# A change to a kernel

A Trainium2 kernel in Tile for eight cores. Each change is traced through the code before it is run; then its result is given, and at the end why.

## The inputs

From the reference program:

~~~python
D_MODEL = 1024
BATCH = 1
SEQ = 512
DEPTH = 1
HEAD_DIM = 64
D_MIX = D_MODEL
D_MIX_A = D_MIX // 2
D_MIX_B = D_MIX - D_MIX_A
N_HEADS_A = D_MIX_A // HEAD_DIM
DIFF_QK_DIM = HEAD_DIM // 2
N_HEADS_B = D_MIX_B // HEAD_DIM
GQA_GROUP = 4
N_KV_B = N_HEADS_B // GQA_GROUP
D_FF = ((8 * D_MODEL // 3 + 127) // 128) * 128
GRID_W = 64
ROPE_THETA = 10000.0
ROPE_AXIS_DIM = HEAD_DIM // 2
N_BUCKETS = 32
MAX_DISTANCE = 128
Q_BLOCK = 128
EPS = 1e-6
COLS_QA = N_HEADS_A * 2 * DIFF_QK_DIM
COLS_KA = N_HEADS_A * 2 * DIFF_QK_DIM
COLS_VA = N_HEADS_A * HEAD_DIM
COLS_QB = N_HEADS_B * HEAD_DIM
COLS_KB = N_KV_B * HEAD_DIM
COLS_VB = N_KV_B * HEAD_DIM
D_IN_PROJ = COLS_QA + COLS_KA + COLS_VA + COLS_QB + COLS_KB + COLS_VB
kernel_name = "hybrid_diffattn_gqa_axialrope_macaron"
_first_inputs = setup_float32
_narrow_inputs = setup_float32
~~~

The reference program's inputs, by name, type and shape, before any split over the cores:

~~~text
x: bfloat16 [1, 512, 1024]
ffn1_norm: bfloat16 [1, 1024]
ffn1_w_gate: bfloat16 [1, 1024, 2816]
ffn1_w_up: bfloat16 [1, 1024, 2816]
ffn1_w_down: bfloat16 [1, 2816, 1024]
mix_norm: bfloat16 [1, 1024]
w_in: bfloat16 [1, 1024, 2304]
lambda_q1: bfloat16 [1, 32]
lambda_k1: bfloat16 [1, 32]
lambda_q2: bfloat16 [1, 32]
lambda_k2: bfloat16 [1, 32]
diff_subln: bfloat16 [1, 64]
q_norm: bfloat16 [1, 64]
k_norm: bfloat16 [1, 64]
rel_bias: bfloat16 [32, 8]
w_out: bfloat16 [1, 1024, 1024]
ffn2_norm: bfloat16 [1, 1024]
ffn2_w_gate: bfloat16 [1, 1024, 2816]
ffn2_w_up: bfloat16 [1, 1024, 2816]
ffn2_w_down: bfloat16 [1, 2816, 1024]
final_norm: bfloat16 [1024]
~~~

## The kernel

This version passes the check below.

~~~python
import math
from contextlib import ExitStack
import numpy as np
import ml_dtypes
import concourse.bass as bass
from concourse import mybir
F32 = mybir.dt.float32
BF = mybir.dt.bfloat16
HF = mybir.dt.float16
AF = mybir.ActivationFunctionType
OP = mybir.AluOpType
AX = mybir.AxisListType
EPS = 1e-6
def input_shard_spec():
    return {
        "x": (None, "core_a", None),
        "ffn1_w_gate": (None, None, ("core_b", "hbm")),
        "ffn1_w_up": (None, None, ("core_b", "hbm")),
        "ffn1_w_down": (None, ("core_b", "hbm"), None),
        "ffn2_w_gate": (None, None, ("core_b", "hbm")),
        "ffn2_w_up": (None, None, ("core_b", "hbm")),
        "ffn2_w_down": (None, ("core_b", "hbm"), None),
        "rel_bias": (None, ("core_a", "core_b", "hbm")),
    }
def _consts():
    bf, hf = ml_dtypes.bfloat16, np.float16
    c = {}
    ident = np.eye(128)
    blk = np.zeros((128, 128))
    blk[:64, :64] = 1
    blk[64:, 64:] = 1
    sel2 = np.zeros((128, 4, 128))
    for R in range(8):
        for q in range(16):
            for h in range(4):
                sel2[R * 16 + q, h, (R // 4) * 64 + q * 4 + h] = 1
    c["cb"] = np.concatenate([blk, ident[::-1]], axis=1).astype(bf)
    c["cs"] = sel2.reshape(128, 512).astype(bf)
    rot = np.zeros((128, 128))
    for i in range(0, 128, 2):
        rot[i + 1, i] = -1.0
        rot[i, i + 1] = 1.0
    pos = np.arange(512)
    inv = 10000.0 ** (-np.arange(0, 32, 2, dtype=np.float32) / 32)
    ang = np.concatenate([(pos // 64)[:, None] * inv, (pos % 64)[:, None] * inv], axis=1)
    ang = np.repeat(ang, 2, axis=1).T
    sel1 = np.zeros((128, 32))
    for R in range(8):
        for q in range(16):
            sel1[R * 16 + q, (R // 4) * 16 + q] = 1
    c["csel"] = sel1.astype(hf)
    c["cf"] = np.concatenate([rot, np.concatenate([np.cos(ang)] * 2), np.concatenate([np.sin(ang)] * 2)], axis=1).astype(hf)
    rel = 511 - np.arange(1024)
    n = np.abs(rel)
    nf = np.maximum(n, 1).astype(np.float32)
    large = 8 + (np.log(nf / np.float32(8)) / np.float32(math.log(16)) * np.float32(8)).astype(np.int32)
    large = np.minimum(large, 15)
    bk = np.where(rel > 0, 16, 0) + np.where(n < 8, n, large)
    c["coh"] = (bk.reshape(128, 8)[:, :, None] == np.arange(32)).astype(bf)
    c["cpair"] = np.kron(np.eye(32), np.ones((4, 4))).astype(np.float32)
    return c
def kernel(tc, ins, outs):
    with tc.manual_schedule():
        _body(tc, ins, outs)
ORDER = """
pB x1g0 lam qk x1g7 x1g5 kz0 kz1 x1g2 S20 x1g1 qr TP01 x1g3 S00 M20 x1g6 sqB prot t1 S10 M00 E20 S31 pV M10 E00 x1g4
t2 E10 M31 pssB S30 t3 rB S21 DA31 vT S01 TA20 M21 TA00 XA20 TP31 qkB XA00 TA31 M30 pvt E21 S11 kBT TP11 M01 vb SB1
E30 TA21 M11 DA01 SB0 TA10 XA31 MB1 DA11 TQ0 TA01 XA10 MB0 SB3 DB1 XA01 TA11 MB3 TA30 DB0 XA11 SB2 AA0 MB2 XA30 DB3
TQ1 TB0 O10 AA1 XA21 RR0 RA0 DB2 AA3 CA0 O11 TB1 EB0 OA0 AA2 RR1 RA1 QA0 TQ3 O13 CA1 EB1 OA1 TB3 RR3 RA3 AB0 QA1 O12 TQ2 CA3
EB3 RR2 RA2 TB2 OA3 AB1 rA1 CA2 RB0 AB3 QA3 Y1 RB1 EB2 OA2 nA1 Y0 QA2 OB0 RB3 OB1 AB2 nA0 OB3 OT1 rA3 RB2 OT0
OX1 nA3 OX0 nA2 OB2 OT3 OT2 OX3 OX2
"""
def _body(tc, ins, outs):
    nc = tc.nc
    out = outs[0]
    V, A, T, G, SP = nc.vector, nc.scalar, nc.tensor, nc.gpsimd, nc.sync
    cst = _consts()
    with ExitStack() as es:
        wp = es.enter_context(tc.sbuf_pool(name="wp", bufs=1))
        sb = es.enter_context(tc.sbuf_pool(name="sb", bufs=1))
        wk = es.enter_context(tc.sbuf_pool(name="wk", bufs=4))
        ps = es.enter_context(tc.psum_pool(name="ps", bufs=1))
        def bank(shape, dtype=F32, name="bank"):
            return ps.tile(shape, dtype, tag="bank", bufs=6, name=name)
        def aux(shape, dtype=F32, name="aux"):
            return ps.tile(shape, dtype, tag="aux", bufs=2, name=name)
        def sync_dep(inst, on):
            tc.add_manual_dep(inst.ins, on.ins.name,
                              mybir.DependencyInfo(mybir.DependencyClass.Sync, mybir.DependencyReason.DATA), reason="pace")
        def const(name, dt, eng, after=None):
            arr = cst[name]
            d = nc.inline_tensor(arr, name=name)
            tl = sb.tile(list(arr.shape), dt, name=name)
            i = eng.dma_start(out=tl[:], in_=d[:])
            if after is not None:
                sync_dep(i, after)
            return tl
        A.preload_act_table_set("natural_log_exp_and_others")
        wz = sb.tile([128, 512], BF, name="wz")
        V.memset(wz[:], 0.0)
        grow = sb.tile([24, 128], BF, name="grow")
        G.dma_start(out=grow[0:8, :], in_=ins["ffn1_norm"][0].rearrange("(c p) -> c p", p=128))
        ident = sb.tile([128, 128], BF, name="ident")
        G.memset(ident[:], 0.0)
        G.affine_select(out=ident[:], in_=ident[:], compare_op=OP.not_equal, fill=1.0, base=0,
                        pattern=[[-1, 128]], channel_multiplier=1)
        rb = sb.tile([128, 1, 32], BF, name="rb")
        G.dma_start(out=rb[:, 0, :], in_=bass.AP(ins["rel_bias"], 0, [[0, 128], [1, 32]]))
        G.dma_start(out=grow[8:16, :], in_=ins["mix_norm"][0].rearrange("(c p) -> c p", p=128))
        G.dma_start(out=grow[16:24, :], in_=ins["ffn2_norm"][0].rearrange("(c p) -> c p", p=128))
        xt = [sb.tile([128, 1024], BF, name=f"x{t}") for t in range(2)]
        def load_x(h):
            for t in range(2):
                SP.dma_start(out=xt[t][:, h * 512:(h + 1) * 512], in_=ins["x"][0, t * 128:(t + 1) * 128, h * 512:(h + 1) * 512])
        load_x(0)
        wgu1 = wp.tile([128, 8, 1408], BF, name="wgu1", tag="wgu")
        def load_gu(dst, wg, wu, groups, first=None):
            for lo, hi in groups:
                r = slice(lo * 128, hi * 128)
                q = [SP.dma_start(out=dst[:, lo:hi, 0:704], in_=wg[0, r, :].rearrange("(c p) f -> p c f", p=128)),
                     SP.dma_start(out=dst[:, lo:hi, 768:1408], in_=wu[0, r, 0:640].rearrange("(c p) f -> p c f", p=128))]
                if hi == 8:
                    q.append(SP.dma_start(out=dst[:, :, 704:768], in_=wu[0, :, 640:704].rearrange("(c p) f -> p c f", p=128)))
                if first is not None:
                    for i in q:
                        sync_dep(i, first)
        def load_d(dst, wd):
            for lo, hi in ((0, 2), (2, 5)):
                SP.dma_start(out=dst[:, lo:hi, :], in_=wd[0, lo * 128:hi * 128, :].rearrange("(b p) d -> p b d", p=128))
            SP.dma_start(out=dst[64:128, 5, :], in_=wd[0, 640:704, :])
        load_gu(wgu1, ins["ffn1_w_gate"], ins["ffn1_w_up"], ((0, 1),))
        load_x(1)
        load_gu(wgu1, ins["ffn1_w_gate"], ins["ffn1_w_up"], ((1, 2), (2, 3), (3, 4), (4, 5), (5, 6), (6, 8)))
        ones = sb.tile([128, 128], BF, name="ones")
        G.memset(ones[:], 1.0)
        wd1 = wp.tile([128, 6, 1024], BF, name="wd1")
        G.memset(wd1[0:64, 5, :], 0.0)
        load_d(wd1, ins["ffn1_w_down"])
        coh = const("coh", BF, SP)
        sel1 = const("csel", HF, SP)[:]
        pid = SP.partition_id()
        kvo = SP.snap((pid // 4) * 64)
        ho = SP.snap(pid * 64)
        wi = wp.tile([128, 8, 384], BF, name="wi")
        w_in = ins["w_in"][0]
        offs = [ho, 512 + ho, 1536 + ho, 2048 + kvo, 1024 + ho, 2176 + kvo]
        def load_wi(k):
            return SP.dma_start(out=wi[:, :, k * 64:(k + 1) * 64],
                                in_=w_in[:, bass.ds(offs[k], 64)].rearrange("(c p) f -> p c f", p=128))
        for k in range(5):
            load_wi(k)
        epst = sb.tile([128, 2], F32, name="epst")
        G.memset(epst[:, 0:1], EPS)
        G.memset(epst[:, 1:2], EPS / 16)
        onesh = sb.tile([128, 128], HF, name="onesh")
        G.memset(onesh[:], 1.0)
        e0 = sb.tile([128, 1], F32, name="e0")
        G.memset(e0[:], 1.0 / 128)
        gsf = sb.tile([128, 1], F32, name="gsf")
        G.memset(gsf[64:128], 1.0)
        wd2 = wp.tile([128, 6, 1024], BF, name="wd2")
        G.memset(wd2[0:64, 5, :], 0.0)
        hT = sb.tile([128, 6, 256], HF, name="hT")
        G.memset(hT[0:64, 5, :], 0.0)
        h2 = sb.tile([128, 6, 256], BF, name="h2")
        G.memset(h2[0:64, 5, :], 0.0)
        rc1 = [[sb.tile([128, 512], HF, name=f"rc1_{t}{d}") for d in range(2)] for t in range(2)]
        hall = [[sb.tile([128, 8, 128], HF, name=f"hall{t}{k}") for k in range(2)] for t in range(2)]
        rall = [sb.tile([128, 8, 32], HF, name=f"rall{t}") for t in range(2)]
        oall = sb.tile([128, 8, 64], BF, name="oall")
        xall = [sb.tile([128, 8, 32 * n], BF, name=f"xall{k}") for k, n in enumerate((2, 2, 4))]
        rall2 = sb.tile([128, 8, 32], F32, name="rall2")
        rc2 = [[sb.tile([128, 512], BF, name=f"rc2_{t}{d}") for d in range(2)] for t in range(2)]
        fall = [sb.tile([128, 8, 256], BF, name=f"fall{k}") for k in range(2)]
        flat = [rc1[t][d] for t in range(2) for d in range(2)] + hall[0] + hall[1] + rall + [oall] + xall + [rall2] + \
               [rc2[t][d] for t in range(2) for d in range(2)] + fall
        cc = es.enter_context(tc.collective(replica_groups=[list(range(8))], shared_outs=[x[:] for x in flat], sems=len(flat)))
        sem_of = {id(x): s for x, s in zip(flat, cc.sems)}
        def send(dst, src, **pat):
            s = sem_of[id(dst)]
            n = cc.remote_dma_broadcast_einops(dst[:], src, remote_sem=s, **pat)
            cc.wait_inc(s, n, acquire=[dst[:]])
        lamv = sb.tile([128, 4, 32], BF, name="lamv")
        for k, nm in enumerate(["lambda_q1", "lambda_k1", "lambda_q2", "lambda_k2"]):
            G.dma_start(out=lamv[:, k, :], in_=ins[nm][0:1, :].broadcast_to([128, 32]))
        gqk = sb.tile([128, 1], BF, name="gqk")
        G.dma_start(out=gqk[0:64], in_=ins["q_norm"][0].rearrange("(p o) -> p o", o=1))
        G.dma_start(out=gqk[64:128], in_=ins["k_norm"][0].rearrange("(p o) -> p o", o=1))
        gsl = sb.tile([128, 1], BF, name="gsl")
        G.dma_start(out=gsl[0:64], in_=ins["diff_subln"][0].rearrange("(p o) -> p o", o=1))
        gf = sb.tile([128, 256], BF, name="gf")
        cb = const("cb", BF, SP)
        blk, flip = cb[:, 0:128], cb[:, 128:256]
        kz = [sb.tile([128, 512], HF, name=f"kz{m}") for m in range(3)]
        for m in range(3):
            G.memset(kz[m][:], 0.0)
        x2z = sb.tile([128, 8, 2, 32, 4], BF, name="x2z")
        G.memset(x2z[:], 0.0)
        vb = sb.tile([128, 4, 2, 65], BF, name="vb")
        G.memset(vb[:], 1.0)
        gqf = sb.tile([128, 1], F32, name="gqf")
        rotg = sb.tile([128, 128], HF, name="rotg")
        cosg = sb.tile([128, 512], HF, name="cosg")
        def lnexp(outt, ss, scale, eps=0):
            A.activation(out=outt, in_=ss, func=AF.Ln, bias=epst[0:ss.shape[0], eps:eps + 1], scale=scale)
            A.activation(out=outt, in_=outt, func=AF.Exp, scale=-0.5)
        def warm(n, name):
            pw = bank([128, 512], name=name)
            for _ in range(n):
                T.matmul(pw[:], lhsT=wz[:, 0:128], rhs=wz[:], start=True, stop=True, skip_group_check=True)
        warm(5, "pw0")
        ss0 = sb.tile([128, 3], F32, name="ss0")
        junk = sb.tile([128, 1024], BF, name="junk", tag="junk0")
        junkv = sb.tile([128, 1024], BF, name="junkv", tag="junk1")
        xnT = sb.tile([128, 8, 256], HF, name="xnT")
        gT = sb.tile([128, 3, 8], F32, name="gT")
        g1f = sb.tile([128, 8], F32, name="g1f")
        pg = aux([128, 8], BF, name="pg")
        pT0a, pT1 = [bank([128, 4, 256], BF, name=f"pT{k}") for k in range(2)]
        pT0b = aux([128, 4, 256], BF, name="pT0b")
        def transpose_x(pT, cs):
            for t in range(2):
                for c in cs:
                    T.transpose(pT[:, c % 4, t * 128:(t + 1) * 128], xt[t][:, c * 128:(c + 1) * 128], ident[:])
        A.activation(out=junk[:, 0:512], in_=xt[0][:, 0:512], func=AF.Square, accum_out=ss0[:, 0:1])
        T.transpose(pg[:], grow[0:8, :], ident[0:8, 0:8])
        V.tensor_scalar(out=g1f[:], in0=pg[:], scalar1=1.0 / 16, scalar2=None, op0=OP.mult)
        for pT, cs in ((pT0a, (0, 1)), (pT0b, (2, 3))):
            transpose_x(pT, cs)
            for c in cs:
                V.tensor_scalar(out=xnT[:, c, :], in0=pT[:, c, :], scalar1=g1f[:, c:c + 1], scalar2=None, op0=OP.mult)
        r0 = sb.tile([128, 2], F32, name="r0")
        r16 = sb.tile([128, 2], F32, name="r16")
        dg = sb.tile([128, 2, 128], HF, name="dg")
        r128 = sb.tile([128, 2], F32, name="r128")
        def second_half():
            transpose_x(pT1, range(4, 8))
            for c in range(4, 8):
                A.activation(out=xnT[:, c, :], in_=pT1[:, c % 4, :], func=AF.Copy, scale=g1f[:, c:c + 1])
            A.activation(out=junk[:, 512:1024], in_=xt[0][:, 512:1024], func=AF.Square, accum_out=ss0[:, 2:3])
            V.tensor_tensor_reduce(out=junkv[:], in0=xt[1][:], in1=xt[1][:], scale=1.0, scalar=0.0,
                                   op0=OP.mult, op1=OP.add, accum_out=ss0[:, 1:2])
            V.tensor_tensor(out=ss0[:, 0:1], in0=ss0[:, 0:1], in1=ss0[:, 2:3], op=OP.add)
            lnexp(r0[:], ss0[:, 0:2], 1.0 / 1024)
            A.preload_act_table_set("silu_and_others")
            V.tensor_scalar(out=r16[:], in0=r0[:], scalar1=16.0, scalar2=None, op0=OP.mult)
            for t in range(2):
                V.tensor_scalar(out=dg[:, t, :], in0=ident[:], scalar1=r16[:, t:t + 1], scalar2=None, op0=OP.mult)
            V.tensor_scalar(out=r128[:], in0=r0[:], scalar1=128.0, scalar2=None, op0=OP.mult)
        def gu(acc, w, rhs, b, c):
            o = acc[b][:] if b < 5 else acc[b][:]
            if b < 5:
                T.matmul(o[:, 0:256], lhsT=w[:, c, b * 128:(b + 1) * 128], rhs=rhs(c),
                         start=(c == 0), stop=(c == 7), skip_group_check=True)
                return T.matmul(o[:, 256:512], lhsT=w[:, c, 768 + b * 128:896 + b * 128], rhs=rhs(c),
                         start=False, stop=(c == 7), skip_group_check=True)
            else:
                T.matmul(o[:, 0:256], lhsT=w[:, c, 640:768], rhs=rhs(c),
                         start=(c == 0), stop=(c == 7), skip_group_check=True)
        def finish(acc, b, rbt, ht, hs):
            lo = 0 if b < 5 else 64
            n = 128 if b < 5 else 64
            tg = wk.tile([128, 256], F32, name="tg", tag="e0")
            V.tensor_tensor(out=tg[lo:128], in0=acc[b][0:n, 0:256], in1=rbt[0:n, :], op=OP.mult)
            s = wk.tile([128, 256], F32, name="sg", tag="e1")
            A.activation(out=s[lo:128], in_=tg[lo:128], func=AF.Silu)
            def second():
                u = acc[b][:, 256:512] if b < 5 else acc[b][64:128, 0:256]
                V.scalar_tensor_tensor(out=ht[lo:128, b, :], in0=s[lo:128], scalar=hs, in1=u, op0=OP.mult, op1=OP.mult)
            return second
        def swiglu(w, rhs, rbt, ht, hs, KO, mids, post=None):
            acc = [bank([128, 512], name=f"acc{b}") for b in range(6)]
            for c in range(KO):
                for b in range(5):
                    i = gu(acc, w, rhs, b, c)
                if c in mids:
                    mids[c]()
            if post is not None:
                post(i)
            prev = None
            for b in range(6):
                for c in range(KO if b < 5 else 0, 8):
                    gu(acc, w, rhs, b, c)
                nxt = finish(acc, b, rbt, ht, hs)
                if prev is not None:
                    prev()
                prev = nxt
            prev()
        rb1 = sb.tile([128, 256], F32, name="rb1")
        gmx = sb.tile([128, 8, 1], F32, name="gmx")
        bvec = sb.tile([128, 8], BF, name="bvec")
        bdram = nc.dram_tensor("bias_vec", [1024], BF)
        bw = sb.tile([128, 896], BF, name="bw")
        def mid1():
            pg = aux([128, 24], BF, name="pg")
            T.transpose(pg[:], grow[:], ident[0:24, 0:24])
            V.tensor_copy(out=gT[:].rearrange("p k c -> p (k c)"), in_=pg[:])
            V.tensor_scalar(out=gmx[:, :, 0], in0=gT[:, 1, :], scalar1=1.0 / 16, scalar2=None, op0=OP.mult)
            prb = aux([128, 256], name="prb")
            for t in range(2):
                T.matmul(prb[:, t * 128:(t + 1) * 128], lhsT=onesh[:], rhs=dg[:, t, :], start=True, stop=True, skip_group_check=True)
            V.tensor_copy(out=rb1[:], in_=prb[:])
        def bias_out():
            A.dma_start(out=bdram[:].rearrange("(p j) -> p j", j=8), in_=bvec[:])
            A.dma_start(out=bw[:], in_=bass.AP(bdram, 0, [[1, 128], [1, 896]]))
        def bias_vec():
            bsel = sb.tile([128, 8, 32], F32, name="bsel")
            G.tensor_tensor(out=bsel[:], in0=coh[:], in1=rb[:].broadcast_to([128, 8, 32]), op=OP.mult)
            bsum = sb.tile([128, 8], F32, name="bsum")
            V.tensor_reduce(out=bsum[:], in_=bsel[:], axis=AX.X, op=OP.add)
            V.tensor_copy(out=bvec[:], in_=bsum[:])
        swiglu(wgu1, lambda c: xnT[:, c, :], rb1, hT, 0.25, 6, {0: second_half, 4: mid1})
        G.tensor_scalar(out=gqf[0:64], in0=gqk[0:64], scalar1=0.125, scalar2=None, op0=OP.mult)
        G.tensor_scalar(out=gqf[64:128], in0=gqk[64:128], scalar1=1.0, scalar2=None, op0=OP.mult)
        G.tensor_scalar(out=gsf[0:64], in0=gsl[0:64], scalar1=0.8, scalar2=None, op0=OP.mult)
        A.preload_act_table_set("natural_log_exp_and_others")
        part1 = [[sb.tile([128, 512], HF, name=f"part1_{t}{d}", tag=f"part{t}{d}") for d in range(2)] for t in range(2)]
        x1p = [bank([128, 8, 2, 16], name=f"x1p{t}") for t in range(2)]
        x1v = [x1p[t][:].rearrange("p c a q -> p c (a q)") for t in range(2)]
        hnT = sb.tile([128, 2, 8, 32], HF, name="hnT")
        sq1 = sb.tile([128, 2, 8, 32], BF, name="sq1")
        x1s = sb.tile([128, 8, 64], F32, name="x1s")
        r1 = sb.tile([128, 2, 32], HF, name="r1")
        r1f = sb.tile([128, 2, 32], F32, name="r1f")
        rnat = sb.tile([128, 512], HF, name="rnat")
        bt = sb.tile([128, 896], F32, name="bt")
        gate = []
        def down1(t, d, bs, pd):
            for b in bs:
                i = T.matmul(pd[:], lhsT=hT[:, b, t * 128:(t + 1) * 128], rhs=wd1[:, b, d * 512:(d + 1) * 512],
                             start=(b == 0), stop=(b == 5))
            return i
        def share1(t, d, pd):
            V.scalar_tensor_tensor(out=part1[t][d][:], in0=pd[:], scalar=r128[:, t:t + 1],
                                   in1=xt[t][:, d * 512:(d + 1) * 512], op0=OP.mult, op1=OP.add)
            send(rc1[t][d], part1[t][d][:], rearrange="R (S q) f -> S (R q) f")
        def send_h(t, k):
            send(hall[t][k], hnT[:, t, 4 * k:4 * k + 4].rearrange("p c f -> p (c f)"), repeat="R p f -> S p R f")
        def gather_x1(t):
            for c in range(8):
                T.matmul(x1p[t][:, c, :, :], lhsT=rc1[t][c // 4][:, (c % 4) * 128:(c % 4 + 1) * 128], rhs=sel1, start=True, stop=True, skip_group_check=True)
            for k in range(2):
                ck = slice(4 * k, 4 * k + 4)
                V.tensor_tensor(out=hnT[:, t, ck], in0=x1v[t][:, ck], in1=gmx[:, ck].broadcast_to([128, 4, 32]), op=OP.mult)
                if k == 0 or t == 1:
                    send_h(t, k)
            A.activation(out=sq1[:, t], in_=x1v[t], func=AF.Square, scale=1.0 / 16)
        def norm_x1(t):
            pss = aux([128, 32], name="pss1")
            for c in range(8):
                gate.append(T.matmul(pss[:], lhsT=ones, rhs=sq1[:, t, c, :], start=(c == 0), stop=(c == 7)))
            A.activation(out=r1f[:, t], in_=pss[:], func=AF.Ln, bias=epst[:, 1:2], scale=1.0 / 1024)
            A.activation(out=r1[:, t], in_=r1f[:, t], func=AF.Exp, scale=-0.5)
            send(rall[t], r1[:, t], repeat="R p f -> S p R f")
            for a in range(2):
                A.activation(out=x1s[:, :, (2 * a + t) * 16:(2 * a + t + 1) * 16], in_=x1v[t][:, :, a * 16:(a + 1) * 16], func=AF.Copy, scale=0.25)
        def nat_r(t):
            for a in range(2):
                V.tensor_copy(out=rnat[:, (2 * a + t) * 128:(2 * a + t + 1) * 128].rearrange("p (r i) -> p r i", r=8),
                              in_=rall[t][:].rearrange("p r (a i) -> p a r i", a=2)[:, a])
        def proj(p, k, t, cs=range(8)):
            po = p[:].rearrange("p (a t r i) -> p t a r i", a=2, t=2, r=8)[:, t]
            for c in cs:
                T.matmul(po, lhsT=wi[:, c, k * 128:(k + 1) * 128],
                         rhs=hall[t][c // 4][:].rearrange("p r (c a i) -> p c a r i", a=2, i=16)[:, c % 4],
                         start=(c == 0), stop=(c == 7), skip_group_check=True)
        pd = bank([128, 512], name="pd1")
        down1(0, 0, range(5), pd)
        pdn = bank([128, 512], name="pd1")
        down1(0, 1, range(2), pdn)
        bias_vec()
        bias_out()
        down1(0, 0, range(5, 6), pd)
        share1(0, 0, pd)
        down1(0, 1, range(2, 6), pdn)
        share1(0, 1, pdn)
        pd = bank([128, 512], name="pd1")
        down1(1, 0, range(1), pd)
        sync_dep(load_wi(5), down1(1, 0, range(1, 4), pd))
        down1(1, 0, range(4, 6), pd)
        share1(1, 0, pd)
        for h in range(2):
            hs = slice(512 + h * 256, 768 + h * 256)
            pd = bank([128, 256], name="pd1h")
            for b in range(6):
                T.matmul(pd[:], lhsT=hT[:, b, 128:256], rhs=wd1[:, b, hs], start=(b == 0), stop=(b == 5))
            V.scalar_tensor_tensor(out=part1[1][1][:, h * 256:(h + 1) * 256], in0=pd[:], scalar=r128[:, 1:2],
                                   in1=xt[1][:, hs], op0=OP.mult, op1=OP.add)
            if h == 0:
                gather_x1(0)
        send(rc1[1][1], part1[1][1][:], rearrange="R (S q) f -> S (R q) f")
        send_h(0, 1)
        norm_x1(0)
        pbt = []
        for lo, hi in ((0, 4), (4, 7)):
            pb = aux([128, 512], name="pbt")
            for j in range(lo, hi):
                T.matmul(pb[:, (j - lo) * 128:(j - lo + 1) * 128], lhsT=bw[:, 768 - 128 * j:896 - 128 * j], rhs=flip,
                         start=True, stop=True, skip_group_check=True)
            pbt.append(pb)
        A.activation(out=bt[:, 0:512], in_=pbt[0][:], func=AF.Copy)
        cf = const("cf", HF, SP, gate[-1])
        rot, cos, sin = cf[:, 0:128], cf[:, 128:640], cf[:, 640:1152]
        pA = bank([128, 512], name="pA")
        pV = bank([128, 512], name="pV")
        pB = bank([128, 512], name="pB")
        lo, hi = range(4), range(4, 8)
        proj(pA, 0, 0, lo)
        gather_x1(1)
        A.activation(out=bt[:, 512:896], in_=pbt[1][:, 0:384], func=AF.Copy)
        proj(pB, 1, 0, lo)
        proj(pV, 2, 0, lo)
        norm_x1(1)
        G.tensor_scalar(out=rotg[:], in0=rot, scalar1=gqf[:], scalar2=None, op0=OP.mult)
        G.tensor_scalar(out=cosg[:], in0=cos, scalar1=gqf[:], scalar2=None, op0=OP.mult)
        proj(pA, 0, 0, hi)
        nat_r(0)
        lsum = sb.tile([128, 2], F32, name="lsum")
        ljunk = sb.tile([128, 32], F32, name="ljunk")
        for k in range(2):
            V.tensor_tensor_reduce(out=ljunk[:], in0=lamv[:, 2 * k, :], in1=lamv[:, 2 * k + 1, :], scale=1.0, scalar=0.0,
                                   op0=OP.mult, op1=OP.add, accum_out=lsum[:, k:k + 1])
        lexp = sb.tile([128, 2], F32, name="lexp")
        A.activation(out=lexp[:], in_=lsum[:], func=AF.Exp)
        nat_r(1)
        proj(pA, 0, 1)
        wo = wp.tile([128, 8, 1024], BF, name="wo")
        for lo in (0, 64):
            i = SP.dma_start(out=wo[lo:lo + 64], in_=ins["w_out"][0, lo * 8:lo * 8 + 512, :].rearrange("(r p) d -> p r d", p=64))
            sync_dep(i, gate[-1])
        wgu2 = wp.tile([128, 8, 1408], BF, name="wgu2", tag="wgu")
        load_gu(wgu2, ins["ffn2_w_gate"], ins["ffn2_w_up"], ((0, 2), (2, 4), (4, 6), (6, 8)), gate[-1])
        sync_dep(SP.dma_start(out=wd2[:, 0:2, :], in_=ins["ffn2_w_down"][0, 0:256, :].rearrange("(b p) d -> p b d", p=128)), gate[-1])
        sync_dep(SP.dma_start(out=wd2[:, 2:4, :], in_=ins["ffn2_w_down"][0, 256:512, :].rearrange("(b p) d -> p b d", p=128)), gate[-1])
        nlam = sb.tile([128, 1], F32, name="nlam")
        x1g = sb.tile([128, 8, 64], F32, name="x1g")
        qk = sb.tile([128, 512], HF, name="qk")
        qr = sb.tile([128, 512], HF, name="qr")
        sqB = sb.tile([128, 512], BF, name="sqB")
        vT = sb.tile([128, 512], BF, name="vT")
        rB = sb.tile([128, 512], HF, name="rB")
        rBf = sb.tile([128, 512], F32, name="rBf", tag="junk0")
        t1 = sb.tile([128, 512], HF, name="t1")
        t2 = sb.tile([128, 512], HF, name="t2")
        t3 = sb.tile([128, 512], HF, name="t3")
        qkB = sb.tile([128, 512], HF, name="qkB")
        rz = sb.tile([128, 4, 3], F32, name="rz")
        c2 = sb.tile([128, 4], F32, name="c2")
        nm = sb.tile([128, 4, 3], F32, name="nm")
        oA = sb.tile([128, 4, 64], F32, name="oA")
        o1 = sb.tile([128, 4, 65], F32, name="o1")
        ez = sb.tile([128, 4], F32, name="ez")
        junkm = sb.tile([128, 512], BF, name="junkm", tag="junk1")
        osb = sb.tile([128, 4, 128], BF, name="osb")
        osend = sb.tile([128, 8, 4, 16], BF, name="osend")
        sqA = sb.tile([128, 64], BF, name="sqA")
        ssA = sb.tile([128, 4], F32, name="ssA")
        rA = sb.tile([128, 4], F32, name="rA")
        st = {}
        ops = {}
        def op(name, eng, dur, deps, alloc=(), free=()):
            def deco(f):
                ops[name] = f
                return f
            return deco
        @op("lam", "V", 0.14, [])
        def _():
            V.tensor_tensor(out=nlam[:], in0=lexp[:, 1:2], in1=lexp[:, 0:1], op=OP.subtract)
            V.tensor_scalar(out=nlam[:], in0=nlam[:], scalar1=-0.2, scalar2=None, op0=OP.add)
        @op("pB", "PE", 1.57, [])
        def _():
            proj(pB, 1, 0, hi)
            proj(pB, 1, 1)
        @op("pV", "PE", 1.57, ["pB"])
        def _():
            proj(pV, 2, 0, hi)
            proj(pV, 2, 1)
        @op("vT", "V", 0.6, ["pV"], free=("bank",))
        def _():
            V.tensor_tensor(out=vT[:], in0=pV[:], in1=rnat[:], op=OP.mult)
        @op("pvt", "PE", 0.25, ["vT"], alloc=("aux",))
        def _():
            st["pvt"] = aux([128, 4, 128], BF, name="pvt")
            for g in range(4):
                T.transpose(st["pvt"][:, g, :], vT[:, g * 128:(g + 1) * 128], ident[:])
        @op("vb", "A", 0.5, ["pvt"], free=("aux",))
        def _():
            A.activation(out=vb[:, :, :, 0:64], in_=st["pvt"][:].rearrange("p g (h v) -> p g h v", h=2), func=AF.Copy)
        @op("qk", "V", 0.6, [], free=("bank",))
        def _():
            V.scalar_tensor_tensor(out=qk[:], in0=pA[:], scalar=32 ** -0.25, in1=rnat[:], op0=OP.mult, op1=OP.mult)
        @op("kz0", "V", 0.2, ["qk"])
        def _():
            V.tensor_copy(out=kz[0][0:32, :], in_=qk[64:96, :])
        @op("kz1", "A", 0.52, ["qk"])
        def _():
            A.activation(out=kz[1][32:64, :], in_=qk[96:128, :], func=AF.Copy)
        @op("qr", "V", 0.6, ["pB"], free=("bank",))
        def _():
            V.tensor_tensor(out=qr[:], in0=pB[:], in1=rnat[:], op=OP.mult)
        @op("sqB", "A", 0.52, ["qr"])
        def _():
            A.activation(out=sqB[:], in_=qr[:], func=AF.Square)
        @op("t1", "G", 1.1, ["qr"])
        def _():
            G.tensor_tensor(out=t1[:], in0=qr[:], in1=cosg[:], op=OP.mult)
        @op("prot", "PE", 0.27, ["qr"], alloc=("bank",))
        def _():
            st["prot"] = bank([128, 512], name="prot")
            T.matmul(st["prot"][:], lhsT=rotg[:], rhs=qr[:], start=True, stop=True)
        @op("t2", "V", 0.6, ["prot"], free=("bank",))
        def _():
            V.tensor_tensor(out=t2[:], in0=st["prot"][:], in1=sin, op=OP.mult)
        @op("t3", "V", 0.335, ["t1", "t2"])
        def _():
            V.tensor_tensor(out=t3[:], in0=t1[:], in1=t2[:], op=OP.add)
        @op("pssB", "PE", 0.27, ["sqB"], alloc=("bank",))
        def _():
            st["pssB"] = bank([128, 512], name="pssB")
            T.matmul(st["pssB"][:], lhsT=blk, rhs=sqB[:], start=True, stop=True)
        @op("rB", "A", 1.1, ["pssB"], free=("bank",))
        def _():
            A.activation(out=rBf[:], in_=st["pssB"][:], func=AF.Ln, bias=epst[:, 0:1], scale=1.0 / 64)
            A.activation(out=rB[:], in_=rBf[:], func=AF.Exp, scale=-0.5)
        @op("qkB", "V", 0.335, ["t3", "rB"])
        def _():
            V.tensor_tensor(out=qkB[:], in0=t3[:], in1=rB[:], op=OP.mult)
        @op("kBT", "V", 0.2, ["qkB"])
        def _():
            V.tensor_copy(out=kz[2][0:64, :], in_=qkB[64:128, :])
        for c in range(8):
            @op(f"x1g{c}", "G", 0.41, [])
            def _(c=c):
                G.tensor_scalar(out=x1g[:, c, :], in0=x1s[:, c, :], scalar1=gT[:, 2, c:c + 1], scalar2=None, op0=OP.mult)
        FLIP = {(0, 1), (1, 1), (3, 1)}
        def av(pO, eT, rev, h):
            for kb in range(4):
                T.matmul(pO, lhsT=eT[:, 3 - kb if rev else kb, :], rhs=vb[:, kb, h, :], start=(kb == 0), stop=(kb == 3), skip_group_check=True)
        for g in range(4):
            sl = slice(g * 128, (g + 1) * 128)
            for m in (0, 1):
                @op(f"S{g}{m}", "PE", 0.27, [f"kz{m}"], alloc=("bank",))
                def _(g=g, m=m, sl=sl):
                    pS = bank([128, 512], name="pS")
                    T.matmul(pS[:], lhsT=qk[:, sl], rhs=kz[m][:], start=True, stop=True)
                    st["S", g, m] = pS
                if (g, m) in FLIP:
                    @op(f"M{g}{m}", "V", 0.61, [f"S{g}{m}"], free=("bank",))
                    def _(g=g, m=m):
                        V.tensor_tensor_reduce(out=junkm[:], in0=st["S", g, m][:], in1=bt[:, 384 - 128 * g:896 - 128 * g], scale=-1.0, scalar=3.0e38,
                                               op0=OP.add, op1=OP.min, accum_out=nm[:, g, m:m + 1])
                    @op(f"DA{g}{m}", "G", 0.575, [f"M{g}{m}"], alloc=("D",))
                    def _(g=g, m=m):
                        D = wk.tile([128, 1, 128], BF, name="D")
                        G.tensor_scalar(out=D[:, 0, :], in0=ident[:], scalar1=nm[:, g, m:m + 1], scalar2=None, op0=OP.mult)
                        st["D", g, m] = D
                    @op(f"TP{g}{m}", "PE", 0.527, [f"kz{m}"], alloc=("bank",))
                    def _(g=g, m=m, sl=sl):
                        pE = bank([128, 4, 128], name="pEa")
                        T.matmul(pE[:], lhsT=flip, rhs=bw[:, 128 * g:128 * g + 512], start=True, stop=False, skip_group_check=True)
                        for j in range(4):
                            T.matmul(pE[:, j, :], lhsT=kz[m][:, (3 - j) * 128:(4 - j) * 128], rhs=qk[:, sl], start=False, stop=False, skip_group_check=True)
                        st["TA", g, m] = pE
                    @op(f"TA{g}{m}", "PE", 0.263, [f"DA{g}{m}", f"TP{g}{m}"], free=("D",))
                    def _(g=g, m=m):
                        T.matmul(st["TA", g, m][:], lhsT=ones[:], rhs=st["D", g, m][:].broadcast_to([128, 4, 128]), start=False, stop=True, skip_group_check=True)
                    @op(f"XA{g}{m}", "A", 0.5, [f"TA{g}{m}"], alloc=(f"eT{m}",), free=("bank",))
                    def _(g=g, m=m):
                        eT = wk.tile([128, 4, 128], BF, tag=f"eT{m}", name="eT")
                        A.activation(out=eT[:], in_=st["TA", g, m][:], func=AF.Exp)
                        st["XA", g, m] = eT
                    continue
                @op(f"M{g}{m}", "V", 0.61, [f"S{g}{m}"], alloc=("sb",), free=("bank",))
                def _(g=g, m=m):
                    sbias = wk.tile([128, 512], F32, name="sbias")
                    V.tensor_tensor_reduce(out=sbias[:], in0=st["S", g, m][:], in1=bt[:, 384 - 128 * g:896 - 128 * g], scale=-1.0, scalar=3.0e38,
                                           op0=OP.add, op1=OP.min, accum_out=nm[:, g, m:m + 1])
                    st["b", g, m] = sbias
                @op(f"E{g}{m}", "A", 0.62, [f"M{g}{m}"], alloc=(f"e{m}",), free=("sb",))
                def _(g=g, m=m):
                    e = wk.tile([128, 512], BF, tag=f"e{m}", name="e")
                    A.activation(out=e[:], in_=st["b", g, m][:], func=AF.Exp, scale=-1.0, bias=nm[:, g, m:m + 1])
                    st["e", g, m] = e
                @op(f"TA{g}{m}", "PE", 0.25, [f"E{g}{m}"], alloc=("aux",), free=(f"e{m}",))
                def _(g=g, m=m):
                    pE = aux([128, 4, 128], BF, name="pE")
                    for kb in range(4):
                        T.transpose(pE[:, kb, :], st["e", g, m][:, kb * 128:(kb + 1) * 128], ident[:])
                    st["TA", g, m] = pE
                @op(f"XA{g}{m}", "A", 0.48, [f"TA{g}{m}"], alloc=(f"eT{m}",), free=("aux",))
                def _(g=g, m=m):
                    eT = wk.tile([128, 4, 128], BF, tag=f"eT{m}", name="eT")
                    A.activation(out=eT[:], in_=st["TA", g, m][:], func=AF.Copy)
                    st["XA", g, m] = eT
            @op(f"AA{g}", "PE", 0.27, [f"XA{g}0", f"XA{g}1", "vb"], alloc=("bank",), free=("eT0", "eT1"))
            def _(g=g):
                pO = bank([128, 2, 65], name="pO")
                for m in range(2):
                    av(pO[:, m, :], st["XA", g, m], (g, m) in FLIP, 0)
                st["AA", g] = pO
            @op(f"O1{g}", "A", 0.105, [f"AA{g}"])
            def _(g=g):
                A.activation(out=o1[:, g, :], in_=st["AA", g][:, 0, :], func=AF.Copy)
            @op(f"RA{g}", "G", 0.08, [f"O1{g}"])
            def _(g=g):
                z1 = o1[:, g, 64:65]
                G.tensor_scalar(out=ez[:, g:g + 1], in0=z1, scalar1=z1, scalar2=EPS, op0=OP.mult, op1=OP.mult)
            @op(f"RR{g}", "V", 0.071, [f"AA{g}"])
            def _(g=g):
                V.reciprocal(out=rz[:, g, 1:2], in_=st["AA", g][:, 1, 64:65])
            @op(f"CA{g}", "V", 0.07, [f"O1{g}", f"RR{g}", "lam"])
            def _(g=g):
                V.tensor_scalar(out=c2[:, g:g + 1], in0=o1[:, g, 64:65], scalar1=nlam[:], scalar2=rz[:, g, 1:2], op0=OP.mult, op1=OP.mult)
            @op(f"OA{g}", "V", 0.196, [f"CA{g}"], free=("bank",))
            def _(g=g):
                V.scalar_tensor_tensor(out=oA[:, g, :], in0=st["AA", g][:, 1, 0:64], scalar=c2[:, g:g + 1], in1=o1[:, g, 0:64], op0=OP.mult, op1=OP.add)
            @op(f"QA{g}", "V", 0.145, [f"OA{g}", f"RA{g}"])
            def _(g=g):
                V.tensor_tensor_reduce(out=sqA[:], in0=oA[:, g, :], in1=oA[:, g, :], scale=1.0 / 64, scalar=ez[:, g:g + 1],
                                       op0=OP.mult, op1=OP.add, accum_out=ssA[:, g:g + 1])
            if g % 2:
                @op(f"rA{g}", "A", 0.33, [f"QA{g}", f"QA{g - 1}"])
                def _(g=g):
                    A.activation(out=rA[:, g - 1:g + 1], in_=ssA[:, g - 1:g + 1], func=AF.Ln)
                    A.activation(out=rA[:, g - 1:g + 1], in_=rA[:, g - 1:g + 1], func=AF.Exp, scale=-0.5)
            @op(f"nA{g}", "V", 0.163, [f"rA{g | 1}"])
            def _(g=g):
                V.tensor_scalar(out=osb[:, g, 0:64], in0=oA[:, g, :], scalar1=rA[:, g:g + 1], scalar2=None, op0=OP.mult)
            @op(f"SB{g}", "PE", 0.27, ["kBT"], alloc=("bank",))
            def _(g=g, sl=sl):
                pS = bank([128, 512], name="pS")
                T.matmul(pS[:], lhsT=qkB[:, sl], rhs=kz[2][:], start=True, stop=True)
                st["SB", g] = pS
            @op(f"MB{g}", "V", 0.6, [f"SB{g}"], free=("bank",))
            def _(g=g):
                V.tensor_reduce(out=nm[:, g, 2:3], in_=st["SB", g][:], axis=AX.X, op=OP.max, negate=True)
            @op(f"DB{g}", "G", 0.575, [f"MB{g}"], alloc=("D",))
            def _(g=g):
                D = wk.tile([128, 1, 128], BF, name="D")
                G.tensor_scalar(out=D[:, 0, :], in0=ident[:], scalar1=nm[:, g, 2:3], scalar2=None, op0=OP.mult)
                st["D", g] = D
            @op(f"TQ{g}", "PE", 0.264, ["kBT"], alloc=("bank",))
            def _(g=g, sl=sl):
                pE = bank([128, 4, 128], name="pEb")
                for kb in range(4):
                    T.matmul(pE[:, kb, :], lhsT=kz[2][:, kb * 128:(kb + 1) * 128], rhs=qkB[:, sl], start=(kb == 0), stop=False, skip_group_check=True)
                st["TB", g] = pE
            @op(f"TB{g}", "PE", 0.263, [f"DB{g}", f"TQ{g}"], free=("D",))
            def _(g=g):
                T.matmul(st["TB", g][:], lhsT=ones[:], rhs=st["D", g][:].broadcast_to([128, 4, 128]), start=False, stop=True, skip_group_check=True)
            @op(f"EB{g}", "A", 0.5, [f"TB{g}"], alloc=("eT2",), free=("bank",))
            def _(g=g):
                eT = wk.tile([128, 4, 128], BF, tag="eT2", name="eT")
                A.activation(out=eT[:], in_=st["TB", g][:], func=AF.Exp)
                st["XB", g] = eT
            @op(f"AB{g}", "PE", 0.14, [f"EB{g}", "vb"], alloc=("bank",), free=("eT2",))
            def _(g=g):
                pO = bank([128, 65], name="pO")
                av(pO[:], st["XB", g], 0, 1)
                st["AB", g] = pO
            @op(f"RB{g}", "V", 0.08, [f"AB{g}"])
            def _(g=g):
                V.reciprocal(out=rz[:, g, 2:3], in_=st["AB", g][:, 64:65])
            @op(f"OB{g}", "A", 0.16, [f"RB{g}"], free=("bank",))
            def _(g=g):
                A.activation(out=osb[:, g, 64:128], in_=st["AB", g][:, 0:64], func=AF.Copy, scale=rz[:, g, 2:3])
            @op(f"OT{g}", "PE", 0.1, [f"nA{g}", f"OB{g}"], alloc=("aux",))
            def _(g=g):
                pOT = aux([128, 128], BF, name="pOT")
                T.transpose(pOT[:], osb[:, g, :], ident[:])
                st["OT", g] = pOT
            @op(f"OX{g}", "A" if g < 3 else "V", 0.2, [f"OT{g}"], free=("aux",))
            def _(g=g):
                if g < 3:
                    A.activation(out=osend[:, :, g, :], in_=st["OT", g][:].rearrange("p (s i) -> p s i", s=8), func=AF.Copy, scale=gsf[:])
                    return
                V.tensor_scalar(out=osend[:, :, g, :], in0=st["OT", g][:].rearrange("p (s i) -> p s i", s=8), scalar1=gsf[:], scalar2=None, op0=OP.mult)
        for k, d in enumerate(("EB3", "AB3")):
            @op(f"Y{k}", "PE", 0.264, [d], alloc=("bank",), free=("bank",))
            def _():
                warm(1, "pwY")
        for name in ORDER.split():
            ops.pop(name)()
        send(oall, osend[:].rearrange("p s g i -> p s (g i)"), rearrange="R p S f -> S p R f")
        warm(4, "pw3")
        pYs = [bank([128, 2, 64], name=f"pY{k}") for k in range(4)]
        xs = [sb.tile([128, 2, 4, n, 32], BF, name=f"xs{k}", tag=("part00", "part01", "junk1")[k]) for k, n in enumerate((2, 2, 4))]
        x2 = sb.tile([128, 8, 64], F32, name="x2")
        sq2 = sb.tile([128, 8, 64], BF, name="sq2")
        for c in range(8):
            for r in range(8):
                T.matmul(pYs[c // 2][:, c % 2, :], lhsT=wo[:, r, c * 128:(c + 1) * 128], rhs=oall[:, r, :],
                         start=(r == 0), stop=(r == 7), skip_group_check=True)
        for k, cs in enumerate(((0, 1), (2, 3), (4, 5, 6, 7))):
            for c in cs:
                V.scalar_tensor_tensor(out=xs[k][:, :, 0, c - cs[0], :], in0=pYs[c // 2][:, c % 2, :].rearrange("p (a t) -> p a t", a=2), scalar=gT[:, 2, c:c + 1],
                                       in1=x1g[:, c, :].rearrange("p (a t) -> p a t", a=2), op0=OP.mult, op1=OP.add)
            A.activation(out=xs[k][:, :, 3, :, :], in_=xs[k][:, :, 0, :, :], func=AF.Copy)
            for j in (1, 2):
                V.tensor_copy(out=xs[k][:, :, j, :, :], in_=xs[k][:, :, 0, :, :])
            send(xall[k], xs[k][:].rearrange("p a j c t -> p (a j) (c t)"), rearrange="R p S f -> S p R f")
        for k in range(2):
            ck = slice(4 * k, 4 * k + 4)
            for m in (2 * k, 2 * k + 1):
                V.tensor_tensor(out=x2[:, 2 * m:2 * m + 2, :], in0=pYs[m][:], in1=x1s[:, 2 * m:2 * m + 2, :], op=OP.add)
            A.activation(out=sq2[:, ck, :], in_=x2[:, ck, :], func=AF.Square)
        warm(4, "pw4")
        def rhs2(c):
            k = min(c // 2, 2)
            return xall[k][:].rearrange("p r (c t i) -> p c t r i", t=2, i=16)[:, c - 2 * k]
        rb2 = sb.tile([128, 256], F32, name="rb2")
        rcol = sb.tile([128, 2], F32, name="rcol")
        late = []
        def post2(i):
            q = [SP.dma_start(out=wd2[64:128, 5, :], in_=ins["ffn2_w_down"][0, 640:704, :]),
                 SP.dma_start(out=wd2[:, 4, :], in_=ins["ffn2_w_down"][0, 512:640, :]),
                 SP.dma_start(out=gf[:], in_=bass.AP(ins["final_norm"], 0, [[0, 32], [256, 4], [1, 256]]))]
            late.extend([const("cs", BF, SP)[:], const("cpair", F32, SP)])
            for k in q:
                sync_dep(k, i)
        def mid2():
            pss = aux([128, 64], name="pss2")
            for c in range(8):
                T.matmul(pss[:], lhsT=ones, rhs=sq2[:, c, :], start=(c == 0), stop=(c == 7))
            r2 = sb.tile([128, 64], F32, name="r2")
            lnexp(r2[:], pss[:], 1.0 / 1024)
            A.preload_act_table_set("silu_and_others")
            rs2 = sb.tile([128, 2, 4, 32], F32, name="rs2")
            for j in range(4):
                V.tensor_copy(out=rs2[:, :, j, :], in_=r2[:].rearrange("p (a t) -> p a t", a=2))
            send(rall2, rs2[:].rearrange("p a j t -> p (a j) t"), rearrange="R p S f -> S p R f")
            V.tensor_copy(out=rb2[:].rearrange("p (t r i) -> p t r i", t=2, r=8), in_=rall2[:].rearrange("p r (t i) -> p t r i", t=2))
        swiglu(wgu2, rhs2, rb2, h2, 1.0, 4, {1: mid2}, post2)
        for t in range(2):
            for a in range(2):
                for h in range(4):
                    G.tensor_copy(out=x2z[:, 2 * h:2 * h + 2, t, a * 16:(a + 1) * 16, h], in_=x2[:, 2 * h:2 * h + 2, (2 * a + t) * 16:(2 * a + t + 1) * 16])
        sel2, pair = late
        A.preload_act_table_set("natural_log_exp_and_others")
        prc = aux([128, 2], name="prc")
        for t in range(2):
            T.matmul(prc[:, t:t + 1], lhsT=rb2[:, t * 128:(t + 1) * 128], rhs=e0[:], start=True, stop=True, skip_group_check=True)
        V.tensor_scalar(out=rcol[:], in0=prc[:], scalar1=0.5, scalar2=None, op0=OP.mult)
        part2 = [[sb.tile([128, 512], BF, name=f"part2_{t}{d}", tag=f"part{t}{d}") for d in range(2)] for t in range(2)]
        def resid2(t):
            pf = aux([128, 256], name="pf")
            for c in range(8):
                T.matmul(pf[:, (c % 2) * 128:(c % 2 + 1) * 128], lhsT=x2z[:, c, t].rearrange("p x h -> p (x h)"), rhs=ident[:],
                         start=(c == 0), stop=False, skip_group_check=True)
            return pf
        def down2(t, d, order):
            pds = [bank([128, 256], name="pd2") for h in range(2)]
            for h, b in order:
                pd = pds[h]
                T.matmul(pd[:], lhsT=h2[:, b, t * 128:(t + 1) * 128], rhs=wd2[:, b, d * 512 + h * 256:d * 512 + (h + 1) * 256],
                         start=(b == 0), stop=(b == 5))
                if b < 5:
                    continue
                if h == 0:
                    V.tensor_scalar(out=part2[t][d][:, 0:256], in0=pd[:], scalar1=rcol[:, t:t + 1], scalar2=None, op0=OP.mult)
                else:
                    A.activation(out=part2[t][d][:, 256:512], in_=pd[:], func=AF.Copy, scale=rcol[:, t:t + 1])
            send(rc2[t][d], part2[t][d][:], rearrange="R (S q) f -> S (R q) f")
        def sum2(t, d, pf):
            for h in range(2):
                T.matmul(pf[:], lhsT=sel2[:, (2 * d + h) * 128:(2 * d + h + 1) * 128], rhs=rc2[t][d][:, h * 256:(h + 1) * 256],
                         start=False, stop=(d == 1 and h == 1), skip_group_check=True)
        ssf = sb.tile([128, 2], F32, name="ssf")
        rf = sb.tile([128, 2], F32, name="rf")
        junkf = sb.tile([128, 256], BF, name="junkf")
        fo = sb.tile([128, 2, 256], BF, name="fo")
        def square(t, pf):
            A.activation(out=junkf[:], in_=pf[:], func=AF.Square, accum_out=ssf[:, t:t + 1])
        def pairs(t):
            pp = bank([128, 1], name="pp")
            T.matmul(pp[:], lhsT=pair[:], rhs=ssf[:, t:t + 1], start=True, stop=True)
            lnexp(rf[:, t:t + 1], pp[:], 1.0 / 1024)
        def final(t, pf):
            V.scalar_tensor_tensor(out=fo[:, t], in0=pf[:], scalar=rf[:, t:t + 1], in1=gf[:], op0=OP.mult, op1=OP.mult)
            send(fall[t], fo[:, t], repeat="R p f -> S p R f")
            for a in range(2):
                (SP if a == 0 or t == 0 else A).dma_start(
                    out=bass.AP(out, (2 * a + t) * 131072, [[256, 64], [16384, 8], [1, 256]]), in_=fall[t][a * 64:(a + 1) * 64, :, :])
        for t, d in ((0, 0), (0, 1), (1, 0), (1, 1)):
            down2(t, d, [(0, b) for b in range(5)] + [(1, b) for b in range(5)] + [(0, 5), (1, 5)] if t == d == 0 else
                  [(h, b) for h in range(2) for b in range(6)])
        pf0 = resid2(0)
        sum2(0, 0, pf0)
        sum2(0, 1, pf0)
        square(0, pf0)
        pf1 = resid2(1)
        pairs(0)
        sum2(1, 0, pf1)
        final(0, pf0)
        sum2(1, 1, pf1)
        square(1, pf1)
        pairs(1)
        final(1, pf1)
~~~

## The check

Each version is built for the chip and then run in the instruction-level simulator with its race detector on. The run must end, and the outputs must be finite and agree with the reference within bounds. A version can fail by a data race, a semaphore race, a deadlock, NaN or inf, wrong values, a read of memory that it has not written, or a refusal by the build. The simulator fills memory that was never written with NaN and refuses most reads of bytes that still belong to an earlier tile. Tile gives a tile its slot at its first write; tiles of one tag take their slots in the order in which the code first writes them, while other ready work may be reordered; a deadlock over slots is found when the kernel is built.

## Change 1, to the kernel above

~~~diff
--- before.py
+++ after.py
@@ -390,15 +390,17 @@
                 gather_x1(0)
         send(rc1[1][1], part1[1][1][:], rearrange="R (S q) f -> S (R q) f")
         send_h(0, 1)
+        warm(1, "pw5")
         norm_x1(0)
+        warm(3, "pw6")
         pbt = []
         for lo, hi in ((0, 4), (4, 7)):
-            pb = aux([128, 512], name="pbt")
+            pb = (bank if lo else aux)([128, 512], name="pbt")
             for j in range(lo, hi):
                 T.matmul(pb[:, (j - lo) * 128:(j - lo + 1) * 128], lhsT=bw[:, 768 - 128 * j:896 - 128 * j], rhs=flip,
                          start=True, stop=True, skip_group_check=True)
             pbt.append(pb)
-        A.activation(out=bt[:, 0:512], in_=pbt[0][:], func=AF.Copy)
+        gather_x1(1)
         cf = const("cf", HF, SP, gate[-1])
         rot, cos, sin = cf[:, 0:128], cf[:, 128:640], cf[:, 640:1152]
         pA = bank([128, 512], name="pA")
@@ -406,11 +408,11 @@
         pB = bank([128, 512], name="pB")
         lo, hi = range(4), range(4, 8)
         proj(pA, 0, 0, lo)
-        gather_x1(1)
+        norm_x1(1)
+        A.activation(out=bt[:, 0:512], in_=pbt[0][:], func=AF.Copy)
         A.activation(out=bt[:, 512:896], in_=pbt[1][:, 0:384], func=AF.Copy)
         proj(pB, 1, 0, lo)
         proj(pV, 2, 0, lo)
-        norm_x1(1)
         G.tensor_scalar(out=rotg[:], in0=rot, scalar1=gqf[:], scalar2=None, op0=OP.mult)
         G.tensor_scalar(out=cosg[:], in0=cos, scalar1=gqf[:], scalar2=None, op0=OP.mult)
         proj(pA, 0, 0, hi)
~~~

### Trace

1. Hunks in order.
- `warm(1, "pw5")` before `norm_x1(0)` and `warm(3, "pw6")` after it: two new "bank" tiles, read operand `wz`.
- `pb = (bank if lo else aux)`: the second bias tile moves from tag "aux" to tag "bank".
- `bt[:, 0:512]` copy moves below `proj(pA, 0, 0, lo)`; `gather_x1(1)` moves above `cf`.
- `norm_x1(1)` moves above the pB and pV projections, directly before both `bt` copies.

2. Legality of the warm-ups. `V.memset(wz[:], 0.0)` fills `wz` at the top. Each matmul writes [128, 512] fp32, which is 2048 bytes, one bank. Nothing reads the tile, so only its slot matters. Names pw5 and pw6 do not repeat pw0, pw3, pw4 or pwY.

3. Which `lo` does the conditional see? Trip one has lo=0, hi=4: aux, with j=0..3 filling columns 0:512. Trip two has lo=4, hi=7: bank, with j=4..6 filling columns 0:384. The reader takes `pbt[1][:, 0:384]` and `pbt[0][:]`, so no unwritten column is read. The rebinding `lo, hi = range(4), range(4, 8)` still precedes the first `proj`, and `gather_x1` uses neither name.

4. Bank slots, six of them. The schedule is manual, so a cycle needs a new first write ahead in the code of an old tile's last access.
- At pw5: both `pd1h` tiles have been read by `V.scalar_tensor_tensor`; x1p[0] is live. One live plus pw5.
- At pw6: `norm_x1(0)` has emitted the `x1s` copies, the last readers of x1p[0].
- At pbt[1], x1p[1], pA: those three are live.
- After `norm_x1(1)` x1p[1] is finished; after the second `bt` copy pbt[1] is finished.
- pB and pV follow: pA, pB, pV live.
The peak in this stretch is three or four. Does an unlucky slot choice matter later? S20, TP01, S00, prot, S10 and S31 come after pV in both versions, with the same live tiles: x1p[1] and pbt[1] already have all their accesses emitted.

5. Aux slots, two of them. The order is now pss1 for t=0, pbt[0], pss1 for t=1. The third first write needs one release while pbt[0] is live, because its copy now sits after `norm_x1(1)`. The t=0 pss1 is last read by the Ln activation inside `norm_x1(0)`, which is earlier on ScalarE and does not depend on pbt[0]. That releases a slot. Next is pvt, after both copies.

6. Could the ScalarE queue close a loop? Its order is Ln, Exp, two `x1s` copies (t=0); Square of x1v[1]; Ln, Exp, two `x1s` copies (t=1); two `bt` copies. TensorE's order is pss1(0), pw6, pbt, gather 1, pA low half, pss1(1), pB, pV. Square needs gather 1; pss1(1) needs Square; Ln needs pss1(1). Every wait points to an earlier line.

7. Cross-core waits. `gather_x1(1)` reads `rc1[1][0]` and `rc1[1][1]`; both sends precede it. The send order is hall[0][0], rc1[1][1], hall[0][1], rall[0], hall[1][0], hall[1][1], rall[1], the same as before. Each destination has its own semaphore through `sem_of[id(dst)]` and is sent once, so no increment meets another wait. pA's low half needs hall[0][0], sent in `gather_x1(0)`. No peer has to finish a later projection first.

8. Do `gate` and `cf` still mean the same? `cf` uses `gate[-1]` before `norm_x1(1)`: the last pss1(0) matmul, as before. `wo` and `wgu2` come after `norm_x1(1)` in both versions, so they wait for the t=1 matmul. `rotg` and `cosg` still follow `cf`.

9. PSUM accumulation. The Trainium skill's PSUM page says a first matmul clears bits across its whole bank and quadrants. pA's low half leaves an open group; pss1(1) starts in an aux bank, and pB and pV have banks of their own. pA's t=1 start follows its high half. Each pbt and gather matmul is a complete start/stop group, so cleared bits cost nothing.

10. Data readers. `bt` is first read by the M ops in ORDER, after both copies. `x1s` halves go to distinct columns through `(2 * a + t) * 16`. VectorE and ScalarE both read bank x1p[1]; that page warns of collisions for reads too, and Tile's same-bank tracking orders these accesses within a tensor.

11. Weighing: no fault was found. The riskiest access is the first write of pss1(1) in aux while pbt[0] is unread; the line `A.activation(out=r1f[:, t], in_=pss[:], func=AF.Ln` of `norm_x1(0)` frees the other slot. The forecast is a pass.

Verdict before the run: it passes the check (chance of passing: 92 in 100).

### Result

The version passed the check.

## Why change 1 passed

A near version deadlocked:

~~~text
concourse.bass_interp.DeadlockException: Deadlock detected!
Tile pss1_563 (needed by I-564, InstMatmult from kernel.py::351) is waiting for a slot of tag 'aux' of pool 'ps' (bufs=2); all of that tag's slots are held by pbt_530, pbt_535.
If the tiles on a line above must be live at the same time, raise bufs= for their tag or give some of them another tag.
Core 0, ins I-565, InstMatmult from kernel.py::351 deadlocked waiting for instruction I-564, InstMatmult from kernel.py::351 to start in instruction I-565
Core 0, ins I-566, InstMatmult from kernel.py::351 deadlocked waiting for instruction I-565, InstMatmult from kernel.py::351 to start in instruction I-566
[cut]
~~~

From that version to this one:

~~~diff
--- before.py
+++ after.py
@@ -396,5 +396,5 @@
         pbt = []
         for lo, hi in ((0, 4), (4, 7)):
-            pb = aux([128, 512], name="pbt")
+            pb = (bank if lo else aux)([128, 512], name="pbt")
             for j in range(lo, hi):
                 T.matmul(pb[:, (j - lo) * 128:(j - lo + 1) * 128], lhsT=bw[:, 768 - 128 * j:896 - 128 * j], rhs=flip,
~~~

The riskiest point is the first write of `pss1` inside `norm_x1(1)`. The change places that call ahead of both `bt` copies, the only readers of the two `pbt` tiles. Tag "aux" has `bufs=2`.

In the near version both tiles came from `pb = aux([128, 512], name="pbt")`. The message says `pss1_563` waits for a slot of 'aux' while all of them are held by `pbt_530`, `pbt_535`. The copies that would release them follow the Ln, Exp and `x1s` copies of `norm_x1(1)` on the in-order ScalarE queue, and that Ln needs `pss1`: a closed loop.

Here `pb = (bank if lo else aux)([128, 512], name="pbt")` sends the second tile to "bank". Only `pbt[0]` holds an aux slot. The other was released when the t=0 Ln read its `pss1`, so the t=1 `pss1` gets it. In "bank", only `x1p[1]`, `pbt[1]` and `pA` are live of six.

In the kernel before the change both tiles were aux, but both copies stood ahead of `norm_x1(1)`. The deciding rule, that a tile whose tag has no free slot waits for one, comes from the message; the slot counts come from the code.

On a chip. No chip run of this version is shown, and a pass in the simulator leaves that open.

The trace in hindsight. The forecast was right, and step 5 decided it: it counted the aux first writes and named the t=0 Ln as the release, while step 6 gave the ScalarE order behind which the copies sit. One false detail in step 5: "Next is pvt, after both copies". The next aux tile in `ORDER` is the `pE` of `TA20`, then that of `TA00`; `pvt` comes later. All of them follow both copies, so the conclusion holds. The pass settles the slot question of steps 4 and 5 and the cross-core order of step 7 for the simulator. No step rested on left-out lines.

To carry over. When a block that first-writes a tile moves ahead of the reads that release earlier tiles of its tag, count the tag's live slots at that write and check whether those reads are queued behind it.
